# A change to a kernel

A Trainium2 kernel in raw Bass. Each change is traced through the code before it is run; then its result is given, and at the end why.

## The inputs

From the reference program:

~~~python
D_MODEL = 1024
BATCH = 1
SEQ = 256
DEPTH = 2
HEAD_DIM = 64
N_HEADS = D_MODEL // HEAD_DIM
MIX_WIDTH = N_HEADS * HEAD_DIM
N_MIXERS = 3
Q_BLOCK = 128
ROPE_THETA = 10000.0
EPS = 1e-6
NEG_INF = -1e30
BIG = 1e30
SCALE = HEAD_DIM ** -0.5
NSA_KV_HEADS = 4
NSA_CMP_LEN = 32
NSA_CMP_STRIDE = 16
NSA_SLC_LEN = 64
NSA_TOPK = 16
NSA_WINDOW = 512
NSA_Q_BLOCK = 64
A_IN = MIX_WIDTH + 6 * NSA_KV_HEADS * HEAD_DIM + 3 * N_HEADS + MIX_WIDTH
SWA_KV_HEADS = 2
SWA_WINDOW = 128
B_IN = MIX_WIDTH + 2 * SWA_KV_HEADS * HEAD_DIM + MIX_WIDTH
C_IN = 3 * MIX_WIDTH + N_HEADS + MIX_WIDTH
DEPTH_2 = 1
CHUNK = 64
N_META = 16
QBLK = 128
SB_HEADS = 8
SB_HEAD_DIM = D_MODEL // SB_HEADS
DF_HEADS = 8
DF_HEAD_DIM = D_MODEL // (2 * DF_HEADS)
SB_W = SB_HEADS * SB_HEAD_DIM
DF_QK_W = DF_HEADS * 2 * DF_HEAD_DIM
DF_V_W = DF_HEADS * 2 * DF_HEAD_DIM
IN_W = 3 * SB_W + 2 * DF_QK_W + DF_V_W
D_FF = -(-(8 * D_MODEL) // (3 * 256)) * 256
_drawn_inputs = setup_inputs
def setup_inputs(seed=0):
    out = dict(first_inputs(seed))
    for name, value in second_inputs(seed + 1).items():
        if name != "x":
            out[name + "_2"] = value
    return out
def setup_inputs(seed=0):
    import zlib
    import numpy as np
    out = dict(_drawn_inputs(seed))
    spreads = {}
    factors = {'norm_gains': 6.056,
     'a_q_gain': 8.0,
     'a_k_gain': 8.0,
     'a_cmp_pos': 3.177,
     'b_q_gain': 8.0,
     'b_k_gain': 8.0,
     'b_sinks': 64.0,
     'b_gate_2': 22.488,
     'lam_q1_2': 24.248,
     'subln_g_2': 71.064,
     'meta_2': 8.0,
     'norm_mix_g_2': 8.0,
     'w_gate_2': 4.451,
     'lam_k1_2': 7.657,
     'lam_q2_2': 8.0,
     'lam_k2_2': 8.0,
     'w_br_sb_2': 5.866,
     'norm_ffn_g_2': 8.0,
     'w_ffn_gate_2': 3.647,
     'w_ffn_up_2': 3.422,
     'w_ffn_down_2': 3.42}
    for name, (base, spread) in spreads.items():
        noise = np.random.default_rng([zlib.crc32(name.encode()), seed]).standard_normal(out[name].shape)
        drawn = base * np.exp(spread * noise) if base else spread * noise
        out[name] = jnp.asarray(drawn.astype(out[name].dtype))
    for name, factor in factors.items():
        out[name] = (out[name] * factor).astype(out[name].dtype)
    return out
~~~

## The kernel

This version passes the check below. Parts that the changes do not touch are left out, as marked.

~~~python
from contextlib import ExitStack
import numpy as np
import concourse.bass as bass
from concourse import mybir
F = mybir.dt.float32
R = mybir.dt.float32r
B16 = mybir.dt.bfloat16
I32 = mybir.dt.int32
ACT = mybir.ActivationFunctionType
ALU = mybir.AluOpType
X = mybir.AxisListType.X
P = 128
D = 1024
T = 256
KT = D // P
# ... lines 16 to 25 left out
RING = 4
# ... lines 27 to 56 left out
def weight_plan(w):
    chunks = []
    first = {}
# ... lines 60 to 74 left out
    def fm(name, m, c0):
        add(name, m.rearrange("(a p) n -> p a n", p=P)[:, :, c0:c0 + 256], KT, 256, 2, "cols")
# ... lines 77 to 81 left out
    add("a_gl", a.rearrange("(a p) n -> p a n", p=P)[:, :, 2560:2608], KT, 48, 1, "rows")
# ... lines 83 to 86 left out
    add("b_kv", b.rearrange("(a p) n -> p a n", p=P)[:, :, 1024:1280], KT, 256, 2, "rows")
# ... lines 88 to 102 left out
    for j in range(8):
        fm("gate", w["w_gate"], 256 * j)
    for j in range(4):
        fm("br_sb", w["w_br_sb"], 256 * j)
    for j in range(4):
        fm("br_df", w["w_br_df"], 256 * j)
# ... lines 109 to 119 left out
def program(nc, io, out):
    chunks, first, NSUB = weight_plan(io)
# ... lines 122 to 124 left out
            sub_of.append((n, j))
    with ExitStack() as ctx:
        def sb(name, shape, dt=F):
            return ctx.enter_context(nc.sbuf_tensor(name, shape, dt))
        raw = sb("raw", [P, RAW, 2 * SLOT])
        w_hi = sb("w_hi", [P, RING, SLOT], R)
# ... lines 131 to 138 stand in the diff
        xres = sb("xres", [P, 2, D])
        xn = sb("xn", [P, 2 * D])
        tmp = sb("tmp", [P, 1792])
        cst = sb("cst", [P, C_END])
        msk = sb("msk", [P, 2 * P], R)
        crr = sb("crr", [P, G_END - G_TRI], R)
        id_slope = sb("id_slope", [P, 2, P], R)
        gb = sb("gb", [P, 6, HD])
        gcol = sb("gcol", [P, 56])
        sub_g = sb("sub_g", [P, P])
        small = sb("small", [P, 760])
        pairs = [ctx.enter_context(nc.psum_tensor(f"banks{i}", [P, 2, 512], F)) for i in range(4)]
        ps = [pairs[i // 2][:, i % 2, :] for i in range(8)]
        S = {}
        for name in (
            "raw0 raw1 raw2 ld_cst ld_stage ld_gb ld_rows ld_pos ld_misc ld_w1 ld_w2 ld_meta ld_fin stored "
            "ld_x0 ld_x1 o_ps hi_ready lo_ready sub_used dve act pool "
            "staged conv gcol_ps gcol_sb "
            "ld_gain0 ld_gain1 ld_gain2 ld_gain3 n_sq n_ss n_rstd n_xn n_tr n_hi n_lo "
            "rp_act rp_rstd rp_free rp_sum rp_out "
            "tq_ps tq_c tq_hi tq_dve cm_pos cm_posw rp_raw rp_c gl_raw gl_ps gl_x0 gl_x gl_t half_bias gates "
            "cm_ps cm_x cm_t cm_hid cm_ps2 cm_var cm_rstd cm_k cm_ps3 cm_kt cm_s cm_sub cm_exp cm_p cm_pt cm_ptsb "
            "s_ready s_max p_exp p_fac p_ready pt_ps pt_sb pt_dve pv z_t z_free og_ready ot_ps ot_hi ot_lo x_new "
# ... lines 162 to 168 stand in the diff
        far = msk[:, 0:P]
        not_after = msk[:, P:2 * P]
        tri = crr[:, 0:P]
        blk = crr[:, G_BLK - G_TRI:G_BLK - G_TRI + P]
        ones_neg = crr[:, G_ONE - G_TRI:G_ONE - G_TRI + P]
        dist = crr[:, G_DIST - G_TRI:G_DIST - G_TRI + 448]
# ... lines 175 to 185 left out
        q_st = o2[:, :, :, :].rearrange("p i a n -> p (i a n)").rearrange("p (a u n) -> p a u n", a=8, u=2)
        k_hi = o1_hi[:, :, :].rearrange("p (g b) n -> p g b n", b=2)
        k_lo = o1_lo[:, :, :].rearrange("p (g b) n -> p g b n", b=2)
# ... lines 189 to 192 left out
        w1 = xn[:, :].rearrange("p (k l n) -> p k l n", k=2, l=16)
# ... lines 194 to 200 left out
        gth = ar[:, 0:4096].rearrange("p (a n) -> p a n", a=16)
        odf = ar[:, 4352:6400].rearrange("p (t n) -> p t n", t=2)
        merged = ar[:, 7424:9472].rearrange("p (a n) -> p a n", a=8)
# ... lines 204 to 210 left out
        gate = sm[:, 48:144].rearrange("p (t b h) -> p t b h", t=2, b=3)
# ... lines 212 to 221 left out
        mt = ar[:, 7168:7296].rearrange("p (a n) -> p a n", a=KT)
        lam = sm[:, 482:490]
        hbias = sm[:, 490:506]
# ... lines 225 to 230 left out
        pos_i = sb("pos_i", [P, 2], I32)
# ... lines 232 to 254 left out
                return w_hi[:, s % RING, 0:2 * a * b].rearrange("p (a b) -> p a b", a=a)[:, :, lo:lo + b]
            return ring[:, s % RING, 0:a * b].rearrange("p (a b) -> p a b", a=a)
        def zb_log(hh):
            return tmp[:, 384 * hh:384 * hh + (384 if hh < 4 else T)]
        ZB = (3, 4, 6, 7, 5)
        SKB = (0, 1, 2, 0, 1, 2, 0, 2)
        def tok(part, kt):
# ... lines 262 to 267 stand in the diff
        block = ctx.enter_context(nc.Block())
        JOBS = (
            [(qt, (a, a + 1), brs) for a in range(0, NH, 2) for qt, brs in ((1, (0,)), (1, (1,)), (0, (0, 1)))],
            [(qt, hs, (0,)) for a in range(0, NH, 4) for qt, hs in ((1, (a, a + 1)), (1, (a + 2, a + 3)), (0, (a, a + 1, a + 2, a + 3)))],
        )
        J0 = (0, len(JOBS[0]))
        JQ = (6, 3)
# ... lines 275 to 290 left out
        def _(sp):
# ... lines 292 to 335 left out
            for tt in range(2):
                sp.wait_ge(S["fin"], tt + 1)
# ... lines 338 to 340 left out
        def _(pe):
# ... lines 342 to 352 left out
            def tm_half(s, j, kt, xh_, xl_, banks, width=512, k_first=0, k_last=KT - 1, free=None):
                wh, wl = split(w_hi, s), split(w_lo, s)
                for i, (lh, ll) in enumerate(zip(xh_(kt), xl_(kt))):
# ... lines 356 to 358 left out
                    if i < 2:
                        last = three(o, lh, ll, wh[:, j, :], wl[:, j, :], kt == k_first, kt == k_last)
                    else:
                        last = meta_rows(o, lh, wh[:, j, :], wl[:, j, :], kt == k_first, kt == k_last)
                return last
            def tm_panel(name_s, xh_, xl_, banks, width=512, rows=2, first_q=0, last_q=None):
                for q in range(first_q, KT // rows if last_q is None else last_q):
# ... lines 366 to 369 left out
                    last.then_inc(S["sub_used"], 1)
            def fm_tile(s, rhs_h, rhs_l, o):
                weights_ready(s)
                wh, wl = split(w_hi, s), split(w_lo, s)
                for kt in range(KT):
                    last = three(o, wh[:, kt, :], wl[:, kt, :], rhs_h(kt), rhs_l(kt), kt == 0, kt == KT - 1)
                last.then_inc(S["sub_used"], 1)
            def wide_tile(s, both, rhs_h, o):
                weights_ready(s)
                wh, wl = split(w_hi, s), split(w_lo, s)
                for kt in range(KT):
                    last = mm(o, wh[:, kt, :], both(kt), start=kt == 0, stop=kt == KT - 1, skip_group_check=True)
                    if kt < KT - 1:
                        mm(o[:, 0:T], wl[:, kt, :], rhs_h(kt), start=False, stop=False, skip_group_check=True)
                    if kt == KT - 2:
                        mm(o[:, 0:T], wl[:, kt + 1, :], rhs_h(kt + 1), start=False, stop=False, skip_group_check=True)
                last.then_inc(S["sub_used"], 1)
            hx = lambda t: lambda kt: [t[:, kt, COL[i]:COL[i] + P] for i in range(2)]
            hxm = lambda t: lambda kt: [t[:, kt, COL[0]:COL[0] + P], t[:, kt, COL[1]:COL[1] + P], h_hi[:, kt, KEYS:KEYS + P]]
            ox = lambda t: lambda kt: [t[:, kt, P * i:P * i + P] for i in range(2)]
            hq = lambda part: lambda kt: tok(part, kt)
            hk = lambda t: lambda kt: t[:, kt, 0:KEYS]
            om = lambda t: lambda kt: t[:, kt, :]
            def norm_transposes(n, tt):
                for half in range(2):
                    pe.wait_ge(S["n_xn"], 4 * n + 2 * tt + half + 1)
                    for j in range(4):
                        a = D * tt + P * (4 * half + j)
                        last = nc.tensor.transpose(ps[4 + 2 * tt + half][:, P * j:P * j + P], xn[:, a:a + P], ident)
                    last.then_inc(S["n_tr"], 1)
            def first_panel(n, name_s, banks, meta=None):
                x_ = [hx(h_hi), hx(h_lo)] if meta is None else [hxm(h_hi), hxm(h_lo)]
                def rows(q, i):
                    s = name_s + q
                    wh, wl = split(w_hi, s), split(w_lo, s)
                    for j in range(2):
                        kt = 2 * q + j
                        o = ps[banks[i]][:, :]
                        if i < 2:
                            last = three(o, x_[0](kt)[i], x_[1](kt)[i], wh[:, j, :], wl[:, j, :], kt == 0, kt == KT - 1)
                        else:
                            last = meta_rows(o, x_[0](kt)[i], wh[:, j, :], wl[:, j, :], kt == 0, kt == KT - 1)
# ... lines 412 to 423 left out
                for q in range(4):
                    if q % 2 == 0:
                        pe.wait_ge(S["n_lo"], 4 * n + 2 + q // 2 + 1)
                    rows(q, 1).then_inc(S["sub_used"], 1)
# ... lines 428 to 440 left out
            def z_tiles(phase, z0, a, b):
                for f in range(a, b):
                    if f >= 2:
                        pe.wait_ge(S["z_free"], 8 * phase + f - 1)
                    fm_tile(z0 + f, hq(0), hq(1), ps[f % 2][:, 0:T])
            def attention(phase, z0):
                jobs, j0 = JOBS[phase], J0[phase]
                n = len(jobs)
                def scores(j):
# ... lines 450 to 455 left out
                    elif j >= 2:
# ... lines 457 to 488 left out
                def meta_transposes():
                    pe.wait_ge(S["m_n"], 1)
                    for k in range(KT):
# ... lines 492 to 500 left out
                def pv(j):
# ... lines 502 to 509 left out
                    for i0 in range(0, len(heads), 2):
                        for br in brs:
                            for kt in range(qt + 1):
                                for i in (i0, i0 + 1):
# ... lines 514 to 516 left out
                                    a = P * ((i * len(brs) + br - brs[0]) * (qt + 1) + kt)
                                    last = mm(ps[6 + quad % 2][lo:lo + 64, c:c + P], vv[br][:, kt, 64 * g:64 * g + 64],
                                              xn[:, 512 * (j % 2) + a:512 * (j % 2) + a + P],
                                              start=kt == 0 if phase else (j == 0 and kt == 0), stop=br == (1 - phase) and kt == qt, skip_group_check=not phase)
# ... lines 521 to 539 left out
            def out_projection(n, ready, base, step, s0, x, hi_lo):
                th, tl = hi_lo
                for q in range(4):
                    if q < 2:
                        pe.wait_ge(S[ready], base + step * (q + 1))
                    elif n == 3:
                        pe.wait_ge(S["y_df"], 8)
                    weights_ready(s0 + q)
                    for j in range(2):
                        last = tm_half(s0 + q, j, 2 * (q % 2) + j, x(th), x(tl), (0, 1) if q < 2 else (2, 3), k_last=KT)
                    last.then_inc(S["sub_used"], 1)
                def rows(q, tt):
                    s = s0 + 4 + q
                    wh, wl = split(w_hi, s), split(w_lo, s)
                    for j in range(2):
                        kt = 4 + 2 * (q % 2) + j
                        last = three(ps[2 * (q // 2) + tt][:, :], x(th)(kt)[tt], x(tl)(kt)[tt], wh[:, j, :], wl[:, j, :], False, kt == KT - 1)
# ... lines 557 to 564 left out
                for q in range(4):
                    rows(q, 1).then_inc(S["sub_used"], 1)
# ... lines 567 to 585 left out
            both = w_hi[:, s % RING, 0:96 * KT].rearrange("p (a b) -> p a b", a=KT)
            for kt in range(KT):
                last = kt == KT - 1
                if last:
                    mm(ps[2][0:48, 0:T], both[:, kt, 0:48], tok(1, kt), start=False, stop=False, skip_group_check=True)
                o = mm(ps[2][0:96, 0:T], both[:, kt, :], tok(0, kt), start=kt == 0, stop=last)
                if not last:
                    mm(ps[2][0:48, 0:T], both[:, kt, 0:48], tok(1, kt), start=False, stop=False, skip_group_check=True)
            o.then_inc(S["sub_used"], 1)
# ... lines 595 to 639 left out
            for kt in range(KT):
                last = three(ps[1][:, 0:T], wh[:, kt, :], wl[:, kt, :], tok(0, kt), tok(1, kt), kt == 0, kt == KT - 1)
                scored = compressed_scores(4 * kt, 4 * kt + 4)
            last.then_inc(S["sub_used"], 1)
# ... lines 644 to 672 left out
            for f in range(8):
                if f >= 4:
                    pe.wait_ge(S["fm_act"], f - 3)
                fm_tile(first["sq"] + f, hq(0), hq(1), ps[f % 4][:, 0:T])
# ... lines 677 to 694 left out
            for f in range(8):
# ... lines 696 to 699 left out
                fm_tile(first["sk"] + f, hk(h_hi), hk(h_lo), ps[SKB[f]][:, 0:KEYS])
# ... lines 701 to 707 left out
            def filler(i):
                if i < 8:
                    pe.wait_ge(S["fm_dve"], 7 + i if i != 1 else 5)
                    fm_tile(first["dk"] + i, hk(h_hi), hk(h_lo), ps[i % 2][:, 0:KEYS])
                elif i < 16:
# ... lines 713 to 720 left out
                    last.then_inc(S["sub_used"], 1)
                else:
# ... lines 723 to 727 left out
                    fm_tile(first["dq"] + q, hq(0), hq(1), ps[q % 2][:, 0:T])
            sp_hi = o2_hi[:, :, :].rearrange("p a n -> p (a n)")
            sp_lo = o2_lo[:, :, :].rearrange("p a n -> p (a n)")
# ... lines 731 to 750 left out
            def z_values(quad, hh):
# ... lines 752 to 756 left out
                mm(o[:, 0:T], vh[:, 0], xn[:, c:c + T], start=True, stop=False)
                mm(o[:, P:T], vh[:, 1], xn[:, c + T:c + 384], start=False, stop=False, skip_group_check=True)
                pe.wait_ge(S["zb_a"], 5 * quad + 5)
                mm(o[:, 0:T], vh[MP * hh:MP * hh + MP, 2], xn[MP * hh:MP * hh + MP, 1536:1792], start=False, stop=True)\
# ... lines 761 to 793 left out
            filler(20)
            z_values(1, 1)
            z_values(1, 2)
            filler(21)
            z_values(1, 3)
            filler(22)
            def gate_tile(f):
# ... lines 801 to 808 stand in the diff
                    pe.wait_ge(S["d_p"], 2 * h)
                isl = id_slope[:, h % 2, :]
                for c in range(2):
                    mm(ps[2 + c][:, 0:448], isl, dist[:, 0:448], start=True, stop=False)
                for a, w, q in ((0, 160, 0), (160, 288, P)):
                    for c in range(2):
                        lo = 64 * c
# ... lines 816 to 826 left out
            def d_pv(h):
# ... lines 828 to 830 left out
                wt = xn[:, 640 * (h % 2):640 * (h % 2) + 640]
                o = ps[6 + h % 2]
                vh = dv[:, :, P * h:P * h + P]
                mm(o[:, 0:P], wt[:, 0:P], vh[:, 0], start=True, stop=False)
                mm(o[:, 0:P], wt[0:MP, 384:512], vh[0:MP, 2], start=False, stop=True)
                mm(o[:, P:T], wt[:, P:T], vh[:, 0], start=True, stop=False)
                mm(o[:, P:T], wt[:, T:384], vh[:, 1], start=False, stop=False)
# ... lines 838 to 849 stand in the diff
            filler(23)
            for h in range(10):
                if 1 <= h < 8:
                    d_scores(h)
                if h == 1:
                    pe.wait_ge(S["zb_olo"], 8)
                if h >= 8:
# ... lines 857 to 874 left out
            for f in range(4, 8):
                br_sb_tile(f)
                if f == 5:
                    odf_transposes()
            pe.wait_ge(S["ot_lo"], 12)
            for f in range(8):
                if f < 4:
# ... lines 882 to 888 stand in the diff
            first_panel(3, s, (0, 1))
            tm_panel(s + 4, hx(h_hi), hx(h_lo), (2, 3))
            s += 8
            a_hi = o2_hi[:, :, :].rearrange("p a n -> p (a n)").rearrange("p (i f n) -> p i f n", i=4, f=2)
            a_lo = o2_lo[:, :, :].rearrange("p a n -> p (a n)").rearrange("p (i f n) -> p i f n", i=4, f=2)
            def act_transposes():
                pe.wait_ge(S["f_a"], 4)
                for half in range(2):
# ... lines 897 to 900 left out
                    last.then_inc(S["f_tr"], 1)
            def down(p, s):
                pe.wait_ge(S["f_lo"], max(p + 1, 2))
                for f in range(2):
# ... lines 905 to 911 left out
                    last.then_inc(S["sub_used"], 1)
            for p in range(2, FFP):
                for up in range(2):
                    if p == 2 and up:
                        act_transposes()
                    elif p == 2:
                        pe.wait_ge(S["f_g"], 2)
                    else:
                        pe.wait_ge(S["f_s"], 2 * (p - 3) + up + 1)
                    for f in range(2):
                        wide_tile(s, both_parts, hq(0), ps[2 * up + f][:, :])
# ... lines 923 to 926 left out
            pe.wait_ge(S["f_lo"], FFP)
            weights_ready(s)
            weights_ready(s + 1)
            for tt in range(2):
                for half in range(2):
# ... lines 932 to 936 left out
                    last.then_inc(S["fin_ps"], 1)
        @block.scalar
        def _(act):
            nxt = [0]
            A = nc.scalar.activation
            def split_hi_to(n):
                while nxt[0] < min(n, NSUB):
                    s = nxt[0]
                    c = sub_of[s][0]
                    act.wait_ge(S[f"raw{c % RAW}"], 16 * (c // RAW + 1))
                    if s >= RING:
                        act.wait_ge(S["sub_used"], s - RING + 1)
                    nc.scalar.copy(split(w_hi, s), rawsub(s)[0]).then_inc(S["hi_ready"], 1)
                    nxt[0] += 1
            def norm_stats(n, tt, half):
                if n:
                    act.wait_ge(S["x_new"], 4 * n - 4 + 2 * tt + half + 1)
                elif half == 0:
                    act.wait_ge(S[f"ld_x{tt}"], 16)
                A(ps[2 * half + tt][:, :], xres[:, tt, 512 * half:512 * half + 512], ACT.Square, scale=float(D) ** -0.5, accum_out=st_ss[:, n, tt, half:half + 1])\
                    .then_inc(S["n_sq"], 1)
            def norm_hi(n, tt):
                for half in range(2):
                    act.wait_ge(S["n_tr"], 4 * n + 2 * tt + half + 1)
                    nc.scalar.copy(h_hi[:, 4 * half:4 * half + 4, COL[tt]:COL[tt] + P], ps[4 + 2 * tt + half][:, :].rearrange("p (a n) -> p a n", a=4))\
# ... lines 962 to 974 left out
            def head_item(done, bank, nq, v_dst, v_src, nth, free_need):
                act.wait_ge(S["sub_used"], done)
                if v_dst is not None:
                    i = nc.scalar.copy(v_dst, v_src)
# ... lines 979 to 984 left out
                A(tmp[:, 1024:1024 + nq], ps[bank][:, 0:nq], ACT.Square).then_inc(S["rp_act"], 1)
            def c_copy(e, i, tt):
                act.wait_ge(S["tq_ps"], e + 1)
                b = ps[e][:, :].rearrange("p (g n) -> p g n", g=4)
                nc.scalar.copy(kT[i][0:64, 0:4, P * tt:P * tt + P], b[0:64]).then_inc(S["act"], 1)
                if tt == 0:
                    nc.scalar.copy(kT[i][64:P, 0:4, 0:P - 1], b[64:P, :, 1:P]).then_inc(S["tq_c"], 1)
                else:
                    nc.scalar.copy(kT[i][64:P, 0:4, P - 1:T - 1], b[64:P, :, 0:P]).then_inc(S["tq_c"], 1)
            def q_hi(e, base, tt, half):
                act.wait_ge(S["tq_ps"], base + e + 1)
                b = tbank(e)[:, :].rearrange("p (a n) -> p a n", a=4)
                for u, (lo, inc) in enumerate(((0, "act"), (64, "tq_hi"))):
                    nc.scalar.copy(q_st[lo:lo + 64, 4 * half:4 * half + 4, u, P * tt:P * tt + P], b[lo:lo + 64]).then_inc(S[inc], 1)
            def key_hi(e, base, br, tt, groups):
                act.wait_ge(S["tq_ps"], base + e + 1)
                b = tbank(e)[:, 0:P * groups].rearrange("p (a n) -> p a n", a=groups)
                nc.scalar.copy(k_hi[:, 0:groups, br, P * tt:P * tt + P], b).then_inc(S["tq_hi"], 1)
            def z_tanh(phase, z0, f):
                act.wait_ge(S["sub_used"], z0 + f + 1)
                A(zs[:, f, :], ps[f % 2][:, 0:T], ACT.Tanh, scale=0.5).then_inc(S["z_t"], 1)
            def attention(phase, z0):
                jobs, j0 = JOBS[phase], J0[phase]
                n = len(jobs)
                for j in range(n + LAG + 2):
# ... lines 1010 to 1014 left out
                    if 0 <= v < n and v % 3 != 2:
# ... lines 1016 to 1019 left out
                        nc.scalar.copy(xn[:, 512 * k:512 * k + 512], ps[4 + k][:, :]).then_inc(S["pt_sb"], 1)
                    if j < n:
# ... lines 1022 to 1028 left out
                        if phase:
                            A(facs[:, 32 + c:32 + c + 4 // (qt + 1)], facs[:, 32 + c:32 + c + 4 // (qt + 1)], ACT.Exp).then_inc(S["act"], 1)
                        for i in range(4 // (qt + 1)):
                            A(t[:, w * i:w * i + w], b[:, w * i:w * i + w], ACT.Exp, bias=nmax[:, c + i:c + i + 1], accum_out=sums[:, c + i:c + i + 1])\
                                .then_inc(S["p_exp" if i == 4 // (qt + 1) - 1 else "act"], 1)
                    if phase == 0 and j == 1:
                        act.wait_ge(S["cm_sub"], 1)
                        A(pc, pc, ACT.Exp).then_inc(S["cm_exp"], 1)
                    q = quad_at(phase, j)
                    if q is not None:
                        act.wait_ge(S["og_ready"], 4 * phase + q + 1)
                        for f in (2 * q, 2 * q + 1):
                            nc.scalar.copy(tok(0, f),
                                           og[:, f, :].rearrange("p (a b) -> p a b", b=P)).then_inc(S["ot_hi" if f % 2 else "act"], 1)
                    split_hi_to(z0 + z_done(phase, j) + RING)
            def out_hi(th):
                for i in range(4):
                    tt, half = i // 2, i % 2
                    act.wait_ge(S["ot_ps"], i + 1)
                    nc.scalar.copy(th[:, 4 * half:4 * half + 4, P * tt:P * tt + P],
# ... lines 1049 to 1063 left out
            A(tmp[:, 0:128], tmp[:, 128:256], ACT.Sin).then_inc(S["staged"], 1)
# ... lines 1065 to 1080 left out
            act.wait_ge(S["sub_used"], first["a_gl"] + 1)
            nc.scalar.copy(gl_raw, ps[2][0:96, 0:T]).then_inc(S["gl_raw"], 1)
# ... lines 1083 to 1088 left out
            A(sm[:, 48:144], sm[:, 48:144], ACT.Tanh, scale=0.5).then_inc(S["gl_t"], 1)
# ... lines 1090 to 1092 left out
            A(xg, xg, ACT.Tanh, scale=0.7978845608028654).then_inc(S["cm_t"], 1)
# ... lines 1094 to 1115 left out
            A(ar[0:META, 4096:5120], meta_in, ACT.Square, accum_out=m_st[:, 0:1]).then_inc(S["m_sq"], 1)
# ... lines 1117 to 1135 left out
            for j in range(2):
                split_hi_to(first["sv"] + 4 * j + 4 + RING - 1)
                act.wait_ge(S["sub_used"], first["sv"] + 4 * j + 4)
                for i in range(3):
                    nc.scalar.copy(sv[:, i, 512 * j:512 * j + 512], ps[(0, 4)[j] + i][:, :]).then_inc(S["sv_free"], 1)
            for f in range(8):
                split_hi_to(first["sq"] + f + RING)
                act.wait_ge(S["sub_used"], first["sq"] + f + 1)
                A(sqT[:, f, :], ps[f % 4][:, 0:T], ACT.Copy, scale=float(P) ** -0.5).then_inc(S["fm_act"], 1)
            def z_exp(quad, hh):
# ... lines 1146 to 1149 left out
                A(l, ps[ZB[hh]][:, 0:l.shape[-1]], ACT.Abs).then_inc(S["zb_abs"], 1)
                act.wait_ge(S["zb_abs"], 2 * (5 * quad + hh) + 1)
                A(l, l, ACT.Exp, scale=-1.0).then_inc(S["zb_abs"], 1)
            def z_logs(quad):
                act.wait_ge(S["zb_abs"], 10 * quad + 10)
                for hh in range(5):
                    A(zb_log(hh), zb_log(hh), ACT.Ln, bias=1.0).then_inc(S["zb_ln"], 1)
            def softplus_hi(quad, hh):
                act.wait_ge(S["zb_sp"], 5 * quad + hh + 1)
                l = zb_log(hh)
                nc.scalar.copy(o2_hi[:, :, :].rearrange("p a n -> p (a n)")[:, 384 * hh:384 * hh + l.shape[-1]], l).then_inc(S["zb_hi"], 1)
            def z_weights(quad, hh):
                act.wait_ge(S["zb_la"], 5 * quad + hh + 1)
                a = xn[:, 384 * hh:384 * hh + (384 if hh < 4 else T)]
                A(a, a, ACT.Exp).then_inc(S["zb_a"], 1)
            def z_out_hi(quad, hh):
                act.wait_ge(S["zb_o"], 4 * quad + hh + 1)
                nc.scalar.copy(o1_hi[:, 4 * quad + hh, :], ps[ZB[hh]][:, 0:T]).then_inc(S["zb_ohi"], 1)
# ... lines 1168 to 1221 left out
            split_hi_to(first["gate"] + RING - 1)
            act.wait_ge(S["lam"], 1)
            A(lam[:, 2:4], lam[:, 0:2], ACT.Exp).then_inc(S["lam"], 1)
            def df_squares(h):
                act.wait_ge(S["d_o"], h + 1)
                for tt in range(2):
                    n = 2 * h + tt
# ... lines 1229 to 1234 stand in the diff
                if u >= 4:
                    act.wait_ge(S["d_tr"], h - 1)
                b = ps[2 + c]
                t = tmp[:, 896 * (h % 2) + 448 * c:896 * (h % 2) + 448 * c + 448]
# ... lines 1239 to 1259 stand in the diff
            norm_stage(3, first["c_out"])
            s = first["ffn"]
            a_hi = o2_hi[:, :, :].rearrange("p a n -> p (a n)")
            split_hi_to(s + 7)
            act.wait_ge(S["sub_used"], s + 4)
            for tt in range(2):
                A(ffa[:, tt, :], ps[tt][:, :], ACT.Tanh, scale=0.5).then_inc(S["f_t"], 1)
                split_hi_to(s + 8 + tt)
            s += 8
            for p in range(2, FFP):
                split_hi_to(s + 1 + RING)
                act.wait_ge(S["sub_used"], s + 2)
                nc.scalar.copy(tmp[:, 0:512].rearrange("p (f n) -> p f n", f=2), pairs[0][:, :, T:2 * T]).then_inc(S["f_c"], 1)
                split_hi_to(s + 2 + RING)
                act.wait_ge(S["f_s"], 2 * (p - 2) + 1)
                act.wait_ge(S["f_a"], 2 * p - 2)
                A(ffa[:, p % 2, :], tmp[:, 0:512], ACT.Tanh, scale=0.5).then_inc(S["f_t"], 1)
                if p == 2:
                    for half in range(2):
                        act.wait_ge(S["f_tr"], half + 1)
                        nc.scalar.copy(a_hi[:, 512 * half:512 * half + 512], ps[4 + half][:, :]).then_inc(S["f_hi"], 1)
                split_hi_to(s + 3 + RING)
                act.wait_ge(S["sub_used"], s + 4)
                nc.scalar.copy(tmp[:, 512:1024].rearrange("p (f n) -> p f n", f=2), pairs[1][:, :, T:2 * T]).then_inc(S["f_c"], 1)
                act.wait_ge(S["f_a"], 2 * p + 2)
                act.wait_ge(S["sub_used"], s + 6 if p == 2 else s)
                nc.scalar.copy(a_hi[:, 512 * (p % 2):512 * (p % 2) + 512], ffa[:, 2 + p % 2, :]).then_inc(S["f_hi"], 1)
# ... lines 1287 to 1289 left out
            for tt in range(2):
                for half in range(2):
                    act.wait_ge(S["x_new"], 13 + 2 * tt + half)
                    A(xn[:, D * tt + 512 * half:D * tt + 512 * half + 512], xres[:, tt, 512 * half:512 * half + 512], ACT.Square, scale=float(D) ** -0.5,
                      accum_out=osd[:, 44 + 2 * tt + half:45 + 2 * tt + half]).then_inc(S["fin_sq"], 1)
            for tt in range(2):
                act.wait_ge(S["fin_x"], 2 * tt + 1)
                act.wait_ge(S["fin_rstd"], tt + 1)
                A(fin_y[:, tt, 0:512], fin_y[:, tt, 0:512], ACT.Copy, scale=osd[:, 34 + tt:35 + tt]).then_inc(S["fin_a"], 1)
                act.wait_ge(S["fin_a"], tt + 1)
                act.dma_start(outd[:, tt, 0:512], fin_y[:, tt, 0:512]).then_inc(S["stored"], 16)
        @block.vector
        def _(dve):
# ... lines 1303 to 1305 left out
            def link(ins):
                chain[0] += 1
                ins.then_inc(S["dve"], 1)
                dve.wait_ge(S["dve"], chain[0])
            def split_lo_to(n):
                while nxt[0] < min(n, NSUB):
                    s = nxt[0]
                    dve.wait_ge(S["hi_ready"], s + 1)
                    if s >= RING:
                        dve.wait_ge(S["sub_used"], s - RING + 1)
# ... lines 1316 to 1323 left out
            def norm_apply(n, tt):
# ... lines 1325 to 1330 left out
                for half in range(2):
                    a = 512 * half
                    V.scalar_tensor_tensor(out=xn[:, D * tt + a:D * tt + a + 512], in0=xres[:, tt, a:a + 512], scalar=st_rs[:, c:c + 1],
                                           in1=gain_row[:, a:a + 512], op0=ALU.mult, op1=ALU.mult).then_inc(S["n_xn"], 1)
            def rope_item(i, done_act, bank, heads, tab, tt, out, norm_i):
# ... lines 1336 to 1342 left out
                b = ps[bank][:, 0:w].rearrange("p (h d) -> p h d", d=HD)
# ... lines 1344 to 1369 left out
            def meta_tokens():
                dve.wait_ge(S["m_ps"], 1)
                V.tensor_tensor(mt, ps[5][:, 0:P].rearrange("p (a n) -> p a n", a=KT), bc(gcol[:, 0:8], [P, KT, META], 2), ALU.mult).then_inc(S["m_mt"], 1)
            def meta_halves():
# ... lines 1374 to 1376 left out
                link(V.tensor_copy(keys[0], bc(mt, [P, KT, 2, META], 2)))
                V.tensor_tensor(keys[1], bc(mt, [P, KT, 2, META], 2), keys[0].bitcast(F), ALU.subtract).then_inc(S["m_h"], 1)
                V.tensor_copy(rows[:, :, :, 0], bc(mt, [P, KT, 4, META], 2)).then_inc(S["m_h"], 1)
                V.tensor_tensor(rows[:, :, :, 1], bc(mt, [P, KT, 4, META], 2), bc(h_hi[:, :, P:P + META].bitcast(F), [P, KT, 4, META], 2), ALU.subtract)\
# ... lines 1381 to 1385 left out
            def attention(phase, z0):
# ... lines 1387 to 1400 left out
                def factors(j):
# ... lines 1402 to 1408 left out
                    else:
# ... lines 1410 to 1412 left out
                        last = V.tensor_tensor(fv, fv, gate[:, qt, 1 + brs[0]:2 + brs[-1], h:h + 2].rearrange("p b h -> p h b"), ALU.mult)
# ... lines 1414 to 1436 left out
                def compressed_factors():
# ... lines 1438 to 1440 left out
                    link(V.tensor_tensor(cf0.rearrange("p (t h) -> p t h", t=2), cf0.rearrange("p (t h) -> p t h", t=2), gate[:, :, 0, :], ALU.mult))
# ... lines 1442 to 1446 left out
                for j in range(n + LAG + 3):
# ... lines 1448 to 1465 left out
                    if 0 <= v < n and v % 3 == 2:
                        dve.wait_ge(S["pt_ps"], j0 + v + 1)
                        dve.wait_ge(S["pv"], j0 + v - 1)
                        V.tensor_copy(xn[:, 512 * (v % 2):512 * (v % 2) + 512], ps[4 + v % 2][:, :]).then_inc(S["pt_dve"], 1)
# ... lines 1470 to 1484 left out
            def residual(n, s0, tt, half):
                if tt == 0:
                    dve.wait_ge(S["o_ps"], 2 * n - 2 + half + 1)
                else:
                    dve.wait_ge(S["sub_used"], s0 + 6 + 2 * half)
# ... lines 1490 to 1669 left out
            sp_hi = o2_hi[:, :, :].rearrange("p a n -> p (a n)")
            sp_lo = o2_lo[:, :, :].rearrange("p a n -> p (a n)")
            def take_sk(f):
                split_lo_to(first["sk"] + f + RING)
                dve.wait_ge(S["sub_used"], first["sk"] + f + 1)
                V.tensor_copy(skT[:, f, :], ps[SKB[f]][:, 0:KEYS]).then_inc(S["fm_dve"], 1)
            def take(i):
                if not 8 <= i < 16:
                    split_lo_to(first["dk"] + i + RING)
                if i < 8:
                    dve.wait_ge(S["sub_used"], first["dk"] + i + 1)
                    V.tensor_copy(dkT[:, i, :], ps[i % 2][:, 0:KEYS]).then_inc(S["fm_dve"], 1)
                elif i < 16:
                    if i % 4 == 3:
                        j = (i - 8) // 4
                        dve.wait_ge(S["sub_used"], first["dk"] + i + 1)
# ... lines 1686 to 1688 left out
                else:
                    q = i - 16
                    dve.wait_ge(S["sub_used"], first["dk"] + i + 1)
                    V.tensor_scalar(dqT[:, q, :], ps[q % 2][:, 0:T], HD ** -0.5, None, ALU.mult).then_inc(S["fm_dve"], 1)
            def softplus(quad, hh):
# ... lines 1694 to 1697 left out
                V.scalar_tensor_tensor(out=xn[:, 384 * hh:384 * hh + w], in0=b[:, 0:w], scalar=0.0, in1=l, op0=ALU.min, op1=ALU.subtract)\
# ... lines 1699 to 1706 left out
            def z_log_weights(quad, hh):
                w = 384 if hh < 4 else T
                dve.wait_ge(S["zb_r"], 5 * quad + hh + 1)
                V.tensor_tensor(xn[:, 384 * hh:384 * hh + w], xn[:, 384 * hh:384 * hh + w], ps[ZB[hh]][:, 0:w], ALU.add).then_inc(S["zb_la"], 1)
            def z_out_lo(quad, hh):
                dve.wait_ge(S["zb_ohi"], 4 * quad + hh + 1)
                V.tensor_tensor(o1_lo[:, 4 * quad + hh, :], ps[ZB[hh]][:, 0:T], o1_hi[:, 4 * quad + hh, :].bitcast(F), ALU.subtract)\
# ... lines 1714 to 1788 left out
                V.tensor_reduce(nmax[:, 2 * u + 1:2 * u + 2], b[:, 160:448], X, ALU.max, negate=True).then_inc(S["d_max"], 1)
            def df_variance(h):
                dve.wait_ge(S["odn_sq"], 2 * h + 2)
                V.tensor_scalar(osd[:, 16 + 2 * h:18 + 2 * h], osd[:, 2 * h:2 * h + 2], 1.0 / P, EPS, ALU.mult, ALU.add).then_inc(S["odn_var"], 1)
            def df_scale(h):
                dve.wait_ge(S["odn_rstd"], h + 1)
                for tt in range(2):
# ... lines 1796 to 1801 stand in the diff
            take(23)
            for h in range(10):
                if h >= 8:
                    split_lo_to(first["br_sb"] + h - 5)
                if h < 8:
                    if h:
                        split_lo_to(first["gate"] + 2 * h + 2)
                        d_max(2 * h)
# ... lines 1810 to 1815 stand in the diff
                    rr = r0[:, 4 * (h % 2):4 * (h % 2) + 4]
                    link(V.reciprocal(rr, sums[:, 4 * h:4 * h + 4]))
                    link(V.tensor_scalar(rr[:, 2:4], rr[:, 2:4], lam[:, 5:6], None, ALU.mult))
                    for i, (a, b) in enumerate(((0, 160), (160, 448))):
                        link(V.tensor_scalar(t1[:, a:b], t1[:, a:b], rr[:, 2 + i:3 + i], None, ALU.mult))
                        last = V.scalar_tensor_tensor(out=t0[:, a:b], in0=t0[:, a:b], scalar=rr[:, i:i + 1], in1=t1[:, a:b], op0=ALU.mult, op1=ALU.add)
# ... lines 1822 to 1827 stand in the diff
                    if v >= 2:
                        dve.wait_ge(S["d_pv"], v - 1)
                    V.tensor_copy(xn[:, 640 * (v % 2):640 * (v % 2) + 384], ps[4][:, 0:384]).then_inc(S["d_wt"], 1)
                    V.tensor_copy(xn[0:MP, 640 * (v % 2) + 384:640 * (v % 2) + 640], ps[5][0:MP, 0:T]).then_inc(S["d_wt"], 1)
                if h >= 2:
                    v = h - 2
                    dve.wait_ge(S["d_pv"], v + 1)
                    V.tensor_copy(odf[:, :, P * v:P * v + P], ps[6 + v % 2][:, 0:T].rearrange("p (t n) -> p t n", t=2)).then_inc(S["d_o"], 1)
                if h >= 4:
                    df_variance(h - 4)
# ... lines 1838 to 1845 stand in the diff
            df_variance(6)
            df_scale(5)
            dve.wait_ge(S["gt_t"], 16)
            br_sb_gated(0)
            df_variance(7)
            df_scale(6)
            br_sb_gated(1)
            df_scale(7)
            for f in range(2, 8):
                br_sb_gated(f)
                if f == 5:
                    out_lo(o2_hi, o2_lo)
# ... lines 1858 to 1866 stand in the diff
                    V.tensor_tensor(o1_lo[:, f - 2, :], merged[:, f - 2, :], o1_hi[:, f - 2, :].bitcast(F), ALU.subtract).then_inc(S["mg_lo"], 1)
            norm_stage(3, first["c_out"])
            s = first["ffn"]
            a_hi = o2_hi[:, :, :].rearrange("p a n -> p (a n)")
            a_lo = o2_lo[:, :, :].rearrange("p a n -> p (a n)")
            split_lo_to(s + 8)
            for tt in range(2):
                dve.wait_ge(S["f_t"], tt + 1)
                V.scalar_tensor_tensor(out=ffa[:, tt, :], in0=ffa[:, tt, :], scalar=1.0, in1=ps[tt][:, :], op0=ALU.add, op1=ALU.mult)\
                    .then_inc(S["f_g"], 1)
                split_lo_to(s + 9 + tt)
            dve.wait_ge(S["sub_used"], s + 8)
            dve.wait_ge(S["f_g"], 2)
            for tt in range(2):
                V.tensor_tensor(ffa[:, 2 + tt, :], ffa[:, tt, :], ps[2 + tt][:, :], ALU.mult).then_inc(S["f_a"], 2)
            s += 8
            def both_halves(p, up):
                dve.wait_ge(S["f_c"], 2 * (p - 2) + up + 1)
                t = tmp[:, 512 * up:512 * up + 512].rearrange("p (f n) -> p f n", f=2)
                V.tensor_tensor(t, t, pairs[up][:, :, 0:T], ALU.add).then_inc(S["f_s"], 1)
            for p in range(2, FFP):
# ... lines 1888 to 1890 left out
                dve.wait_ge(S["f_t"], p + 1)
                V.scalar_tensor_tensor(out=ffa[:, p % 2, :], in0=ffa[:, p % 2, :], scalar=1.0, in1=tmp[:, 0:512], op0=ALU.add, op1=ALU.mult)\
                    .then_inc(S["f_a"], 1)
                if p == 2:
                    for half in range(2):
                        dve.wait_ge(S["f_hi"], half + 1)
                        V.tensor_tensor(a_lo[:, 512 * half:512 * half + 512], ps[4 + half][:, :], a_hi[:, 512 * half:512 * half + 512].bitcast(F),
                                        ALU.subtract).then_inc(S["f_lo"], 1)
                split_lo_to(s + 3 + RING)
                both_halves(p, 1)
                dve.wait_ge(S["f_s"], 2 * (p - 2) + 2)
                dve.wait_ge(S["f_a"], 2 * p + 1)
                dve.wait_ge(S["f_lo"], p - 1)
                V.tensor_tensor(ffa[:, 2 + p % 2, :], ffa[:, p % 2, :], tmp[:, 512:1024], ALU.mult).then_inc(S["f_a"], 1)
                dve.wait_ge(S["f_hi"], p + 1)
                V.tensor_tensor(a_lo[:, 512 * (p % 2):512 * (p % 2) + 512], ffa[:, 2 + p % 2, :], a_hi[:, 512 * (p % 2):512 * (p % 2) + 512].bitcast(F),
                                ALU.subtract).then_inc(S["f_lo"], 1)
# ... lines 1908 to 1910 left out
            for tt in range(2):
                for half in range(2):
                    a = 512 * half
                    xx = xres[:, tt, a:a + 512]
                    dve.wait_ge(S["fin_ps"], 2 * tt + half + 1)
                    V.scalar_tensor_tensor(out=xx, in0=ps[4 + 2 * tt + half][:, :], scalar=0.5, in1=xx, op0=ALU.mult, op1=ALU.add).then_inc(S["x_new"], 1)
                    dve.wait_ge(S["x_new"], 13 + 2 * tt + half)
                    V.tensor_tensor(fin_y[:, tt, a:a + 512], xx, fin_g[:, a:a + 512], ALU.mult).then_inc(S["fin_x"], 1)
                dve.wait_ge(S["fin_sq"], 2 * tt + 2)
                V.tensor_scalar(osd[:, 32 + tt:33 + tt], osd[:, 44 + 2 * tt:45 + 2 * tt], osd[:, 45 + 2 * tt:46 + 2 * tt], EPS, ALU.add, ALU.add)\
                    .then_inc(S["fin_sum"], 1)
            for tt in range(2):
                dve.wait_ge(S["fin_rstd"], tt + 1)
                dve.wait_ge(S["fin_x"], 2 * tt + 2)
                V.tensor_scalar(fin_y[:, tt, 512:D], fin_y[:, tt, 512:D], osd[:, 34 + tt:35 + tt], None, ALU.mult).then_inc(S["fin"], 1)
        @block.gpsimd
        def _(pool):
# ... lines 1928 to 1980 left out
            G.tensor_scalar(hbias, gcol[:, 8:24], 0.5, None, ALU.mult).then_inc(S["half_bias"], 1)
# ... lines 1982 to 1995 left out
            for tt in range(2):
                rstd(osd[:, 34 + tt:35 + tt], osd[:, 32 + tt:33 + tt], "fin_sum", tt + 1, "fin_rstd")
# ... lines 1998 to 2027 left out
~~~

## The check

Each version is built for the chip and then run in the instruction-level simulator with its race detector on. The run must end, and the outputs must be finite and agree with the reference within bounds. A version can fail by a data race, a semaphore race, a deadlock, NaN or inf, wrong values, a read of memory that it has not written, or a refusal by the build. The simulator fills memory that was never written with NaN and refuses most reads of bytes that still belong to an earlier tile.

## Change 1, to the kernel above

~~~diff
--- before.py
+++ after.py
@@ -131,8 +131,8 @@
         w_lo = sb("w_lo", [P, RING, SLOT], R)
         h = sb("h", [P, 2, KT, W_H], R)
         h_hi, h_lo = h[:, 0], h[:, 1]
-        o1_hi = sb("o1_hi", [P, KT, T], R)
-        o1_lo = sb("o1_lo", [P, KT, T], R)
+        o1 = sb("o1", [P, 2, KT, T], R)
+        o1_hi, o1_lo = o1[:, 0], o1[:, 1]
         o2 = sb("o2", [P, 2, KT, T], R)
         o2_hi, o2_lo = o2[:, 0], o2[:, 1]
         ar = sb("ar", [P, 14848])
@@ -162,7 +162,7 @@
             "m_sq m_var m_rstd m_n m_ps m_mt m_h "
             "fm_act fm_dve sv_free zb_ps zb_abs zb_ln zb_sp zb_hi zb_lo zb_r zb_la zb_a zb_o zb_ohi zb_olo dv_free "
             "idsl d_ps d_max d_p d_w d_tr d_wt d_pv d_o lam gt_t odn_sq odn_var odn_rstd odn "
-            "f_c f_s y_sb y_df mg_hi mg_lo f_t f_g f_a f_tr f_hi f_lo fin_ps fin_sq fin_sum fin_rstd fin_x fin_a fin"
+            "f_c f_s g_c g_s y_sb y_df mg_hi mg_lo f_t f_g f_a f_tr f_hi f_lo fin_ps fin_sq fin_sum fin_rstd fin_x fin_a fin"
         ).split():
             S[name] = ctx.enter_context(nc.semaphore(name))
         ident = cst[:, C_ID:C_ID + P]
@@ -262,6 +262,8 @@
             return (h_hi, h_lo)[part][:, kt, 0:2 * COL[1]].rearrange("p (a b) -> p a b", b=COL[1])[:, :, 0:P]
         def both_parts(kt):
             return h[:, :, kt, 0:2 * COL[1]].rearrange("p i (a b) -> p i a b", b=COL[1])[:, :, :, 0:P]
+        def second_half(n):
+            return xn[:, 1536 + T * (n % 2):1536 + T * (n % 2) + T]
         def bc(ap, shape, at):
             return ap.unsqueeze(at).broadcast_to(shape)
         ctx.enter_context(nc.allow_low_precision(reason="float32r halves of exact splits"))
@@ -801,8 +803,8 @@
                 if f < 2:
                     pe.wait_ge(S["fm_dve"], 23 + f)
                 else:
-                    pe.wait_ge(S["gt_t"], f - 1)
-                fm_tile(first["gate"] + f, hq(0), hq(1), ps[f % 2][:, 0:T])
+                    pe.wait_ge(S["g_s"], f - 1)
+                wide_tile(first["gate"] + f, both_parts, hq(0), ps[f % 2][:, :])
             def d_scores(h):
                 pe.wait_ge(S["idsl"], h + 1)
                 if h >= 1:
@@ -838,12 +840,12 @@
                 mm(o[:, P:T], wt[0:MP, 512:640], vh[0:MP, 2], start=False, stop=True).then_inc(S["d_pv"], 1)
             def br_sb_tile(f):
                 if f < 2:
-                    pe.wait_ge(S["gt_t"], 15 + f)
+                    pe.wait_ge(S["g_s"], 15 + f)
                 elif f < 4:
                     pe.wait_ge(S["d_p"], 13 + f)
                 else:
                     pe.wait_ge(S["y_sb"], f - 3)
-                fm_tile(first["br_sb"] + f, om(o1_hi), om(o1_lo), ps[f % 4][:, 0:T])
+                wide_tile(first["br_sb"] + f, lambda kt: o1[:, :, kt], om(o1_hi), ps[f % 4][:, :])
             pe.wait_ge(S["dv_free"], 6)
             pe.wait_ge(S["zb_olo"], 5)
             d_scores(0)
@@ -882,7 +884,7 @@
                     pe.wait_ge(S["y_sb"], f + 5)
                 else:
                     pe.wait_ge(S["y_df"], f - 3)
-                fm_tile(first["br_df"] + f, om(o2_hi), om(o2_lo), ps[f % 4][:, 0:T])
+                wide_tile(first["br_df"] + f, lambda kt: o2[:, :, kt], om(o2_hi), ps[f % 4][:, :])
             pe.wait_ge(S["y_df"], 6)
             out_projection(3, "mg_lo", 0, 2, first["c_out"], ox, (o1_hi, o1_lo))
             s = first["ffn"]
@@ -1229,6 +1231,16 @@
                     if n:
                         act.wait_ge(S["odn_sq"], n)
                     A(xn[:, 1280:1280 + P], odf[:, tt, P * h:P * h + P], ACT.Square, accum_out=osd[:, n:n + 1]).then_inc(S["odn_sq"], 1)
+            def copy_half(n, s, bank):
+                act.wait_ge(S["sub_used"], s + 1)
+                if n >= 2:
+                    act.wait_ge(S["g_s"], n - 1)
+                nc.scalar.copy(second_half(n), ps[bank][:, T:2 * T]).then_inc(S["g_c"], 1)
+            def gate_tanh(u):
+                act.wait_ge(S["g_s"], u + 1)
+                if u == 0:
+                    act.wait_ge(S["pool"], 1)
+                A(gth[:, u, :], gth[:, u, :], ACT.Tanh, scale=0.5, bias=hbias[:, u:u + 1]).then_inc(S["gt_t"], 1)
             for u in range(16):
                 h, c = u // 2, u % 2
                 act.wait_ge(S["d_max"], u + 1)
@@ -1239,21 +1251,27 @@
                 A(t[:, 0:160], b[:, 0:160], ACT.Exp, bias=nmax[:, 2 * u:2 * u + 1], accum_out=sums[:, 2 * u:2 * u + 1]).then_inc(S["act"], 1)
                 A(t[:, 160:448], b[:, 160:448], ACT.Exp, bias=nmax[:, 2 * u + 1:2 * u + 2], accum_out=sums[:, 2 * u + 1:2 * u + 2]).then_inc(S["d_p"], 1)
                 split_hi_to(first["gate"] + u + RING)
-                act.wait_ge(S["sub_used"], first["gate"] + u + 1)
-                if u == 0:
-                    act.wait_ge(S["pool"], 1)
-                A(gth[:, u, :], ps[u % 2][:, 0:T], ACT.Tanh, scale=0.5, bias=hbias[:, u:u + 1]).then_inc(S["gt_t"], 1)
+                copy_half(u, first["gate"] + u, u % 2)
+                if u:
+                    gate_tanh(u - 1)
                 if c == 1 and h >= 3:
                     df_squares(h - 3)
+            gate_tanh(15)
             for h in range(5, 8):
                 split_hi_to(first["br_sb"] + h - 5 + RING)
                 df_squares(h)
-            split_hi_to(first["br_sb"] + 5 + RING)
+                copy_half(11 + h, first["br_sb"] + h - 5, h - 5)
+            for f in range(3, 6):
+                split_hi_to(first["br_sb"] + f + RING)
+                copy_half(16 + f, first["br_sb"] + f, f % 4)
             out_hi(o2_hi)
-            split_hi_to(first["br_sb"] + 7 + RING)
+            for f in range(6, 8):
+                split_hi_to(first["br_sb"] + f + RING)
+                copy_half(16 + f, first["br_sb"] + f, f % 4)
             for f in range(9):
                 if f < 8:
                     split_hi_to(first["br_df"] + f + RING)
+                    copy_half(24 + f, first["br_df"] + f, f % 4)
                 if f >= 1:
                     act.wait_ge(S["y_df"], f)
                     nc.scalar.copy(o1_hi[:, f - 1, :], merged[:, f - 1, :]).then_inc(S["mg_hi"], 1)
@@ -1796,6 +1814,13 @@
                     o = odf[:, tt, P * h:P * h + P]
                     V.scalar_tensor_tensor(out=o, in0=o, scalar=r1[:, 2 * h + tt:2 * h + tt + 1], in1=sub_g[:, :], op0=ALU.mult, op1=ALU.mult)\
                         .then_inc(S["odn"], 1)
+            def gate_sum(u):
+                dve.wait_ge(S["g_c"], u + 1)
+                V.tensor_tensor(gth[:, u, :], second_half(u), ps[u % 2][:, 0:T], ALU.add).then_inc(S["g_s"], 1)
+            def branch_sum(n, bank):
+                dve.wait_ge(S["g_c"], n + 1)
+                V.tensor_tensor(second_half(n), second_half(n), ps[bank][:, 0:T], ALU.add).then_inc(S["g_s"], 1)
+                dve.wait_ge(S["g_s"], n + 1)
             dve.wait_ge(S["pool"], 1)
             d_max(0)
             d_max(1)
@@ -1810,6 +1835,7 @@
                         split_lo_to(first["gate"] + 2 * h + 3)
                         d_max(2 * h + 1)
                     split_lo_to(first["gate"] + 2 * h + 4)
+                    gate_sum(2 * h)
                     dve.wait_ge(S["d_p"], 2 * h + 2)
                     t0 = tmp[:, 896 * (h % 2):896 * (h % 2) + 448]
                     t1 = tmp[:, 896 * (h % 2) + 448:896 * (h % 2) + 896]
@@ -1822,6 +1848,8 @@
                         link(last)
                     twice = t0[:, 0:320].rearrange("p (a n) -> p a n", a=2)
                     V.tensor_copy(twice[:, :, P + META:P + MP], twice[:, :, P:P + META]).then_inc(S["d_w"], 1)
+                if h < 8:
+                    gate_sum(2 * h + 1)
                 if 1 <= h <= 8:
                     v = h - 1
                     dve.wait_ge(S["d_tr"], v + 1)
@@ -1838,8 +1866,8 @@
                 if h >= 5:
                     df_scale(h - 5)
             def br_sb_gated(f):
-                dve.wait_ge(S["sub_used"], first["br_sb"] + f + 1)
-                V.scalar_tensor_tensor(out=merged[:, f, :], in0=gth[:, f, :], scalar=1.0, in1=ps[f % 4][:, 0:T], op0=ALU.add, op1=ALU.mult)\
+                branch_sum(16 + f, f % 4)
+                V.scalar_tensor_tensor(out=merged[:, f, :], in0=gth[:, f, :], scalar=1.0, in1=second_half(f), op0=ALU.add, op1=ALU.mult)\
                     .then_inc(S["y_sb"], 1)
                 split_lo_to(first["br_sb"] + f + 1 + RING)
             split_lo_to(first["br_sb"] + 1 + RING)
@@ -1858,9 +1886,9 @@
             for f in range(10):
                 if f < 8:
                     split_lo_to(first["br_df"] + f + RING)
-                    dve.wait_ge(S["sub_used"], first["br_df"] + f + 1)
+                    branch_sum(24 + f, f % 4)
                     t = tmp[:, 1280 + T * (f % 2):1280 + T * (f % 2) + T]
-                    link(V.scalar_tensor_tensor(out=t, in0=gth[:, 8 + f, :], scalar=1.0, in1=ps[f % 4][:, 0:T], op0=ALU.add, op1=ALU.mult))
+                    link(V.scalar_tensor_tensor(out=t, in0=gth[:, 8 + f, :], scalar=1.0, in1=second_half(f), op0=ALU.add, op1=ALU.mult))
                     V.tensor_tensor(merged[:, f, :], merged[:, f, :], t, ALU.add).then_inc(S["y_df"], 1)
                 if f >= 2:
                     dve.wait_ge(S["mg_hi"], f - 1)
~~~

### Trace

1. The diff, hunk by hunk.
   - `o1_hi`, `o1_lo` become halves of one tensor `o1` of the same total size.
   - Semaphores `g_c`, `g_s` are added.
   - `second_half(n)` is `xn[:, 1536+256*(n%2) : +256]`: two slots.
   - `gate_tile` becomes `wide_tile` on bank f%2, and waits on `g_s` instead of `gt_t`.
   - `br_sb_tile` and the br_df tiles become `wide_tile` on bank f%4.
   - ACT gains `copy_half` (bank columns 256:512 to a slot, increments `g_c`) and `gate_tanh` (in place on `gth`).
   - DVE gains `gate_sum` (slot plus bank to `gth`) and `branch_sum` (slot plus bank to slot). Both increment `g_s`; `br_sb_gated` and the br_df loop then read the slot.

2. Tensor and operands. `o1` is [P, 2, 8, 256], the same bytes as before. `o1[:, :, kt]` is [P, 2, 256], 512 moving columns, and the output is one full bank of 512 fp32. The Trainium skill's PSUM page allows 512 columns in one bank. Legal.

3. Arithmetic of `wide_tile`. The kt=0 matmul starts the whole bank with hi weights on hi (columns 0:256) and on lo (256:512). The low weights on hi go to 0:256 for kt 0 to 6 as each passes, and kt=7's is issued in the kt=6 trip. The last full matmul stops the group. Adding the two halves gives hi·hi + lo·hi + hi·lo. The sum is complete.

4. Does `second_half` land on live xn? `wt` uses 0:1280 and `df_squares` uses 1280:1408. The quad weights reach 1536:1792, read by `z_values`. `copy_half(0)` waits `sub_used >= first["gate"]+1`, raised by a matmul issued after `z_values(1, 3)`, and the TensorE page says matmuls complete in program order. The slots at 1536:2048 are free by then.

5. Gate tiles, banks 0 and 1. Tile f>=2 waits `g_s >= f-1`, so `gate_sum(f-2)` has finished, and it had waited `g_c >= f-1`, so the ACT copy of that bank is over too. The ACT copy and the DVE read of one bank are ordered by `g_c`. At f=2: `g_s >= 1`; at f=15: `g_s >= 14`. No bank conflict.

6. Gate slots. `copy_half(n)` for n>=2 waits `g_s >= n-1`, the end of `gate_sum(n-2)`, which is the slot's only reader in the gate phase. n=2 waits 1, n=8 waits 7, n=15 waits 14. `gate_tanh(u)` waits `g_s >= u+1` before it reads `gth[:, u]`. The `pool` wait for `hbias` moves into it at u=0. Closed.

7. Can the gate loop stop? At h the DVE issues `d_max(2h)` and `d_max(2h+1)` before `gate_sum(2h)`. ACT needs `d_max` 2h+1 for the exponentials of u=2h, then copies. For u=2h+1 ACT copies before `gate_tanh(2h)`, which needs `g_s` 2h+1, given by `gate_sum(2h)`. The printed waits form no cycle. PE's placement of the gate tiles in its h loop is in left-out lines.

8. Branch banks. br_sb tile 0 waits `g_s >= 15` (`gate_sum(14)`, bank 0) and tile 1 waits 16. Tiles 2 and 3 wait `d_p` 15 and 16, the last exponentials on banks 2 and 3. Tile f>=4 waits `y_sb >= f-3`, which follows `branch_sum(16+f-4)` on the same bank. br_df tile f<4 waits `y_sb >= f+5`, and f>=4 waits `y_df >= f-3`. The banks hold.

9. Branch slots. `copy_half` uses the same rule, `act.wait_ge(S["g_s"], n - 1)`. Does that cover every reader of the slot now? For n=16, `branch_sum` writes the slot in place and increments: `V.tensor_tensor(second_half(n), second_half(n), ps[bank][:, 0:T], ALU.add).then_inc(S["g_s"], 1)`, so `g_s` = 17. Only afterwards does the DVE issue `V.scalar_tensor_tensor(out=merged[:, f, :], ..., in1=second_half(f)`, which increments `y_sb`, not `g_s`.
   Slot 0 is columns 1536:1792, and `copy_half(18)` writes it. It waits `sub_used >= first["br_sb"]+3` and `g_s >= 17`. Both can hold while the `scalar_tensor_tensor` of f=0 is still to run or running.

10. Does another wait order that pair?
   - PE side: br_sb tile 2 waits `d_p >= 15`, not `y_sb`.
   - ACT side before `copy_half(18)`: `split_hi_to(first["br_sb"] + 2 + RING)` waits `raw` loads and `sub_used`; `df_squares(7)` waits `d_o >= 8` and `odn_sq`. `d_o` comes from the DVE's earlier loop, before `br_sb_gated(0)`.
   - `copy_half(17)` needs `g_s >= 16`, earlier still.
   None of them names `y_sb >= 1`. The read on DVE and the write on ACT are unordered.

11. A middle trip and later ones. `copy_half(20)` (f=4, slot 0) needs `y_sb >= 3` to be safe. Its tile gives only `y_sb >= 1`, and `g_s >= 19` comes before the read by f=2. `copy_half(22)`, after `out_hi`, has `g_s >= 21` and tile 6's `y_sb >= 3`, where 5 is needed; `out_hi` shows only a wait on `ot_ps`. `copy_half(24)` has `y_sb >= 5` from br_df tile 0, where 7 is needed. In the br_df loop itself ACT waits `y_df >= f` in each trip, so `copy_half(24+f)` for f>=2 follows `y_df >= f-1`, after the slot's read. Those trips close.

12. Liveness of the branch phase. `copy_half(18)` needs `branch_sum(16)`, after `df_scale(5)` and `gt_t` 16, which ACT gives before its branch copies. `df_variance(7)` needs `odn_sq` 16, issued before `copy_half(18)`. Copies 19 to 21 precede `out_hi`, and PE's `odf_transposes` follows tile 5, which needs only `y_sb` 2. It advances. `g_c` is raised by ACT alone and `g_s` by DVE alone.

13. Weighing. Sums, banks, operands and progress hold. The slot's reuse in the br_sb phase is guarded by the in-place sum's increment, and the slot's later reader sits behind that increment. ACT's write of `second_half(18)` against DVE's read of `second_half(0)` has no ordering on any schedule. The race detector is expected to report this data race on `xn[:, 1536:1792]` first. Wrong values would be only a possible consequence.

Verdict before the run: it fails with a data race (chance of passing: 5 in 100).

### Result

The version failed with a data race.

~~~text
RaceCondition: Single-core race (core 0)
WRITE(xn) without proper synchronization with prior op READ(xn) which is DVE instruction #770, but this WRITE is only synchronized with DVE instructions through #769.
Prior Instruction I-8971 : DVE TensorScalarPtr wait:S[g_s]>=17 out=[dt.float32@ar_set+7424:[[14848, 128], [1, 256]]] in=[dt.float32@ar_set:[[14848, 128], [1, 256]], 1, dt.float32@xn_set+1536:[[2048, 128], [1, 256]]] op0=AluOpType.add reverse0=False op1=AluOpType.mult reverse1=False apply_transpose=False is_tensor_scalar_addr=False is_scalar_tensor_tensor=True is_tensor_tensor_scan=False negate_second_output=False  update:S[y_sb]++1
Current Instruction I-6887 : ACT TensorCopy wait:S[g_s]>=17 out=[dt.float32@xn_set+1536:[[2048, 128], [1, 256]]] in=[dt.float32@banks1_set+256:[[1024, 128], [1, 256]]]  update:S[g_c]++1
~~~

## Trying a fix

Steps 9 to 11 found this fault. I-8971 is the DVE read of `second_half(0)`, #770, which raises `y_sb`; I-6887 is `copy_half(18)`, whose wait `g_s` >= 17 reaches only #769, the in-place sum. From n=18 the copy must wait for the slot's last reader: `y_sb` n-17 through n=25, then `y_df` n-25.

~~~diff
--- before.py
+++ after.py
@@ -1234,5 +1234,9 @@
             def copy_half(n, s, bank):
                 act.wait_ge(S["sub_used"], s + 1)
-                if n >= 2:
+                if n >= 26:
+                    act.wait_ge(S["y_df"], n - 25)
+                elif n >= 18:
+                    act.wait_ge(S["y_sb"], n - 17)
+                elif n >= 2:
                     act.wait_ge(S["g_s"], n - 1)
                 nc.scalar.copy(second_half(n), ps[bank][:, T:2 * T]).then_inc(S["g_c"], 1)
~~~

Copy 18 now waits `y_sb` 1, copy 25 waits `y_sb` 8 and copy 31 waits `y_df` 6, each raised after the slot's last read. The new risk is a stop, but `y_sb` n-17 needs only copies up to n-2, and ACT's splits run ahead of it; `out_hi` precedes copy 22, so `out_lo` is served before `y_sb` 7 is needed. Copies 16 and 17 keep `g_s`. A hidden second race in left-out lines is the remaining doubt. Chance of passing: 88 in 100.

The patched version passed the check.

The failed run shows that copy 18 needs the reader's count; that copies 19 to 25 need it as well follows from the printed waits. The pass shows that the added waits suffice for the check and leave the branch phase able to finish. It was not run on a chip. The patch cures the fault and keeps the whole change. ACT gives up copying tile n's half before the slot's last reader ends. The `y_df` branch adds no order: before copy 26, trip 1 has already waited `y_df` 1, and so on for later copies.

## Why change 1 failed

A wait protects a reused slot only if reaching its count implies that the slot's last read has ended: the reader itself raises the semaphore, or the raise is ordered after that read. In the gate phase `g_s` met that rule, since `gate_sum` reads the slot and raises `g_s` itself. Before the change the multiply read the bank directly and ACT copied no half, so no slot was shared.

The rule comes from the code and the message. A chip could be harmed: the Trainium skill's architecture page calls unsynced concurrent access to the same memory a real hazard, and a late read would take tile 2's half.

The trace in hindsight. Steps 9 and 10 decided it and hold.

Step 11 has one false phrase: "ACT waits `y_df >= f` in each trip". The code has `if f >= 1:`, so trip 0 has no such wait, and trip 1 copies before it. Copy 25 therefore sees only tile 1's `y_sb >= 6` where the reader of f=7 gives 8, and is open like copy 24. The step's conclusion for f>=2 stands.

The further pairs in step 11 (copies 20, 22, 24) are not in the message; the patched version orders them all through `y_sb`. Step 7 left PE's gate-tile placement to unprinted lines; the passing run, with that order unchanged, ended.

To carry over. When a buffer's sum becomes in place and another instruction reads the result, check that the next writer of that slot is ordered after the last read, by the reader's own increment or by one ordered after it. The sum's increment alone does not give that order.
